# A change to a kernel

A Trainium2 kernel in raw Bass. Each change is traced through the code before it is run; then its result is given, and at the end why.

## The inputs

From the reference program:

~~~python
D_MODEL = 1024
BATCH = 1
SEQ = 1024
DEPTH = 2
DEC_BATCH = 1
DEC_SEQ = 64
PAST_LEN = 256
CHUNK = 64
HEAD_DIM = 64
D_MIX = D_MODEL
RMS_EPS = 1e-6
NEG_INF = -1e30
N_EVEN = (DEPTH + 1) // 2
N_ODD = DEPTH // 2
H_A = (D_MIX // 2) // HEAD_DIM
KVH_A = 2
G_A = H_A // KVH_A
WINDOW = 128
A_LEFT = WINDOW // CHUNK
A_KEEP = min(WINDOW, PAST_LEN)
T5_BUCKETS = 32
T5_MAX_DIST = 128
C_B = D_MIX // 2
H_B = C_B // HEAD_DIM
DECAY_LORA = 64
ICLR_LORA = 64
VRES_LORA = 32
GATE_LORA = 128
LNX_EPS = 64e-5
B_SPLITS = (C_B, DECAY_LORA, C_B, C_B, ICLR_LORA, GATE_LORA)
B_PROJ = sum(B_SPLITS)
H_C = (D_MIX // 2) // HEAD_DIM
C_LEFT = 8
C_KEEP = min(C_LEFT * CHUNK, PAST_LEN)
REL_CLIP = 128
C_D = D_MIX // 2
CONV_W = 31
LN_EPS = 1e-5
D_FF = -(-8 * D_MODEL // (3 * 256)) * 256
E_SPLITS = (H_A * HEAD_DIM, KVH_A * HEAD_DIM, KVH_A * HEAD_DIM, B_PROJ)
O_SPLITS = (H_C * HEAD_DIM, H_C * HEAD_DIM, H_C * HEAD_DIM, 2 * C_D)
E_IN = sum(E_SPLITS)
O_IN = sum(O_SPLITS)
~~~

The reference program's inputs, by name, type and shape:

~~~text
x_prompt: float32 [1, 1024, 1024]
x_sample: float32 [1, 64, 1024]
cache_a_k: float32 [1, 1, 128, 2, 64]
cache_a_v: float32 [1, 1, 128, 2, 64]
state_b_wkv: float32 [1, 1, 8, 64, 64]
state_b_shift: float32 [1, 1, 1792]
cache_c_k: float32 [1, 1, 256, 8, 64]
cache_c_v: float32 [1, 1, 256, 8, 64]
state_d_conv: float32 [1, 1, 30, 512]
norm_mix_g: float32 [2, 1024]
norm_ffn_g: float32 [2, 1024]
norm_final_g: float32 [1024]
t5_table: float32 [32, 8]
w_in_e: float32 [1, 1024, 2560]
w_out_e: float32 [1, 1024, 1024]
a_sink: float32 [1, 8]
b_mu: float32 [1, 1792]
b_w0: float32 [1, 512]
b_w2: float32 [1, 64, 512]
b_a0: float32 [1, 512]
b_a2: float32 [1, 64, 512]
b_g2: float32 [1, 128, 512]
b_kk: float32 [1, 512]
b_ka: float32 [1, 512]
b_rk: float32 [1, 8, 64]
b_lnx_w: float32 [1, 512]
b_lnx_b: float32 [1, 512]
b_v0: float32 [0, 512]
b_v1: float32 [0, 512, 32]
b_v2: float32 [0, 32, 512]
w_in_o: float32 [1, 1024, 2560]
w_out_o: float32 [1, 1024, 1024]
c_rel_table: float32 [1, 8, 257]
d_dw_w: float32 [1, 31, 512]
d_dw_b: float32 [1, 512]
d_ln_g: float32 [1, 512]
d_ln_b: float32 [1, 512]
ffn_w_gate: float32 [2, 1024, 2816]
ffn_w_up: float32 [2, 1024, 2816]
ffn_w_down: float32 [2, 2816, 1024]
~~~

## The kernel

This version passes the check below. Parts that the changes do not touch are left out, as marked.

~~~python
from contextlib import ExitStack
import numpy as np
import concourse.bass as bass
from concourse import mybir
F32 = mybir.dt.float32
F32R = mybir.dt.float32r
ACT = mybir.ActivationFunctionType
ALU = mybir.AluOpType
AX = mybir.AxisListType.X
ds = bass.ds
P = 128
D = 1024
# ... lines 13 to 29 left out
WP = W1 - DEC + P
BLOCKS = 9
WAVE = 3
LEVELS = 6
# ... lines 34 to 43 left out
ZW = UW - (TAPS - 1)
VEC_A, VEC_C = 384, 768
def repeat(eng, start, end, body):
    if end - start <= 1:
        for i in range(start, end):
            body(i)
    else:
        with eng.Fori(start, end) as i:
            body(i)
class Chain:
# ... lines 54 to 63 left out
    def loop(self, start, end, per, body):
        if end - start <= 1:
            for i in range(start, end):
                body(i)
            return
        first = self.n
        with self.eng.Fori(start, end) as i:
            self.extra = (i - start) * per
            body(i)
        assert self.n - first == per, (self.n - first, per)
        self.extra = 0
        self.n = first + per * (end - start)
def trunk(nc, d):
    ctx = ExitStack()
    with ctx:
# ... lines 79 to 113 left out
        def whole(t):
            return t[tuple(slice(None) for _ in t.shape)]
# ... lines 116 to 119 left out
        ident = const("ident", [P, P])
# ... lines 121 to 124 left out
        level_mask = const("level_mask", [P, LEVELS - 1, P])
# ... lines 126 to 138 left out
        at_rt = const("at_rt", [P, 2, WP])
# ... lines 140 to 142 left out
        v_cur = const("v_cur", [P, WP])
# ... lines 144 to 146 left out
        xx = at("xx", [P, 2, 2, WAVE, P], pair0)
        y_sb = at("y_sb", [P, 2, WAVE, P], pair0 + 6144)
        sa = const("sa", [P, 2, WAVE, 4, P])
        y_mid = at("y_mid", [P, W1], cursor[0] - 4 * 2 * WAVE * 4 * P)
        y_var = at("y_var", [P, W1], cursor[0] - 4 * 2 * WAVE * 4 * P + 4 * W1)
        bt_level = const("bt_level", [P, 2, WAVE, P])
        tm = const("tm", [P, WAVE, 4, P])
# ... lines 154 to 159 left out
        bk_hat = const("bk_hat", [P, 2, WAVE * P])
# ... lines 161 to 165 left out
        x0_mask = const("x0_mask", [P, 2, P])
# ... lines 167 to 184 left out
        ln_t = at("ln_t", [P, 4, NT], H0)
        ln_r = at("ln_r", [P, NT], H0 + 4 * tok)
        cursor[0] = hid0
        pick_a = const("pick_a", [P, VEC_A])
        pick_c = const("pick_c", [P, 3, VEC_C])
        table_a = const("table_a", [P, 8])
        table_c = const("table_c", [P, 3, 8])
        vec_sb = const("vec_sb", [P, 2, VEC_C])
        PS = ctx.enter_context(nc.psum_tensor("PS", [P, 8, 512], F32))
        x_home = nc.dram_tensor("x_home", (P, KT, NT), F32, kind="Internal").ap()
        vec_home = nc.dram_tensor("vec_home", (2, 8, VEC_C), F32, kind="Internal")
        names = """first_sums gains_loaded consts_loaded w_loaded0 w_loaded1 w_hi_ready w_lo_ready product_done evac_done
            h_hi_ready h_lo_ready sq_done sum_done stat_done stat_read ms_ready rstd_ready gate_ready
            u_ready hid_ready hid_hi_ready hid_lo_ready dve_chain act_chain pool_chain barrier stored x_saved y_ready
# ... lines 199 to 205 stand in the diff
            p_ready pt_done pt_ev pv_done o_ev sk_ready conv_done z_ready zc_pool_ready
            conv_staged cstate_loaded lnm_done lnc_ready lnv_done lnr_ready lnq_ready lnz_ready silu_ready""".split()
        sm = {n: sem(n) for n in names}
        w_loaded = [sm["w_loaded0"], sm["w_loaded1"]]
        x_loaded = [sem(f"x_loaded{g}") for g in range(NG)]
        stages = [("w_e", 20, KT, 0), ("w_oe", 8, KT, 0)]
        for k0, kn in FFN_GROUPS:
            stages += [("w_gu0", 2 * kn, KT, 2 * k0), ("w_d0", 8, kn, k0)]
        stages += [("w_o", 20, KT, 0), ("w_oo", 8, KT, 0)]
        for k0, kn in FFN_GROUPS:
            stages += [("w_gu1", 2 * kn, KT, 2 * k0), ("w_d1", 8, kn, k0)]
        bases = list(np.cumsum([0] + [s[1] for s in stages]))
        tiles_k = [s[2] for s in stages for _ in range(s[1])]
        n_tiles = int(bases[-1])
# ... lines 220 to 229 left out
        def pe_tile(pe, n, slot, kn, hi, lo, before=None):
# ... lines 231 to 245 left out
        def pe_stage(pe, s, hi, lo, before=None, norm=None, between=None):
# ... lines 247 to 249 left out
            if between:
                between()
# ... lines 252 to 275 left out
        def sp_tile(sp, s, slot, i):
# ... lines 277 to 280 left out
            src = d[name][i + first, :, :, :] if not name.startswith("w_d") else d[name][i, :, first:first + kn, :]
            sp.dma_start(w_raw[slot][:, 0:kn, :], src).then_inc(w_loaded[slot], 16)
# ... lines 283 to 291 left out
        def act_hi(act, j, slot, base, kn):
# ... lines 293 to 295 left out
            act.activation(w_hi[slot][:, 0:kn, :], w_raw[slot][:, 0:kn, :], ACT.Copy).then_inc(sm["w_hi_ready"], 1)
# ... lines 297 to 336 left out
        def act_h(act, norm, h, order):
            for i, g in order:
                c0, cn = GROUPS[g]
                wait_x(act, norm, i, g)
                act.activation(h_hi[:, ds(i, 1), c0:c0 + cn], x[:, ds(i, 1), c0:c0 + cn], ACT.Copy,
# ... lines 342 to 355 left out
        def pool_sq(pool, norm, i, count=1):
            for g, (c0, cn) in enumerate(GROUPS):
# ... lines 358 to 363 left out
                pool.tensor_tensor(sumsq[:, c0:c0 + cn], sumsq[:, c0:c0 + cn], sq_t[:, g, 0:cn],
                                   ALU.add).then_inc(sm["sum_done"], count)
        POOL_SQ = 3
        def dve_first_squares(dve, chain):
            for g, (c0, cn) in enumerate(GROUPS):
                dve.tensor_tensor(rstd[:, c0:c0 + cn], x[:, POOL_SQ, c0:c0 + cn], x[:, POOL_SQ, c0:c0 + cn], ALU.mult)
                n = []
                for i in range(POOL_SQ + 1, KT):
# ... lines 372 to 376 left out
                    n.append(chain.step(dve.tensor_tensor(rstd[:, c0:c0 + cn], rstd[:, c0:c0 + cn], t, ALU.add)))
                chain.wait(n[-1])
            dve.tensor_copy(up_t[:, 0, 0:1], rstd[:, 0:1]).then_inc(sm["first_sums"], 1)
        def dve_rstd(dve, norm):
            for g, (c0, cn) in enumerate(GROUPS):
                n = norm * NG + g
                dve.wait_ge(sm["stat_done"], n + 1)
                dve.tensor_scalar(rstd[:, c0:c0 + cn], PS[:, 6 + n % 2, 0:cn], 1.0 / D, RMS_EPS,
                                  ALU.mult, ALU.add).then_inc(sm["stat_read"], 1)
# ... lines 386 to 408 left out
        def dve_in_even(dve, chain):
# ... lines 410 to 424 left out
            chain(dve.tensor_copy(pb[:, :, 1 + SEQ:2 + SEQ], shift_in[:, :].unsqueeze(2)))
            dve.tensor_copy(shift_out[:, 0, :].unsqueeze(2), pb[:, :, SEQ:SEQ + 1])
            chain(dve.tensor_copy(shift_out[:, 1, :].unsqueeze(2), pb[:, :, PBW - 1:PBW]))
            shifted = []
            for i in range(6):
                for g, (c0, cn) in enumerate(GROUPS):
                    dve_scaled(dve, i + (bases[0] + NPB), i % 2, g, akvq[:, i, c0:c0 + cn])
                for t in range(NPB * i // 6, NPB * (i + 1) // 6):
# ... lines 433 to 435 left out
                    ins = dve.scalar_tensor_tensor(pb[:, t, 1:PBW], shift_t[:, t % 2, :], mu[:, t:t + 1],
                                                   pb[:, t, 1:PBW], ALU.mult, ALU.add)
# ... lines 438 to 504 left out
        def act_hidden(act, s, layer, k0, kn):
            gate = act_gate(act, ACT.Silu, bases[s])
            def work(j, slot):
# ... lines 508 to 510 left out
                for g, (c0, cn) in enumerate(GROUPS):
                    act.wait_ge(sm["hid_ready"], j * NG + (NG * (layer * FT + k0) + g + 1))
                    act.activation(hid_hi[:, ds(j, 1), c0:c0 + cn], hid_t[:, g % 2, 0:cn], ACT.Copy)\
# ... lines 514 to 525 left out
        def dve_residual(dve, s, after=None):
            def pair(j):
                for slot in range(2):
                    i = 2 * j + slot
                    for g, (c0, cn) in enumerate(GROUPS):
                        dve.wait_ge(sm["product_done"], i * NG + (bases[s] * NG + g + 1))
                        dve.tensor_tensor(x[:, ds(i, 1), c0:c0 + cn], PS[:, NG * slot + g, 0:cn],
                                          x[:, ds(i, 1), c0:c0 + cn], ALU.add).then_inc(sm["evac_done"], 1)
# ... lines 534 to 545 left out
        def act_concat(act, layer):
            for i, g in by_group:
                for (a, b), src in concat_source(layer, i, g):
                    ins = act.activation(h_hi[:, i, a:b], src, ACT.Copy)
                ins.then_inc(sm["h_hi_ready"], 1)
        def dve_concat(dve, layer, first):
            for n, (i, g) in enumerate(by_group):
                dve.wait_ge(sm["h_hi_ready"], first + n + 1)
                for (a, b), src in concat_source(layer, i, g):
                    ins = dve.tensor_tensor(h_lo[:, i, a:b], src, h_hi[:, i, a:b].bitcast(F32), ALU.subtract)
                ins.then_inc(sm["h_lo_ready"], 1)
        def block_cols(b):
            return b * P if b < BLOCKS - 1 else W1 - DEC
# ... lines 559 to 562 left out
        halves = [slice(0, HD), slice(HD, P)]
        def over_pairs(loop, between, waves):
            between(0, None)
            def pair(m):
                waves(m)
                between(m + 1, m)
            loop(0, PAIRS - 1, pair)
            waves(PAIRS - 1)
            between(None, PAIRS - 1)
        def rwkv_act(act):
            act.activation(pb[0:HD, 12, 1:PBW], pb[0:HD, 12, 1:PBW], ACT.Tanh).then_inc(sm["squashed"], 1)
            act.activation(pb[:, 13, 1:PBW], pb[:, 13, 1:PBW], ACT.Sigmoid).then_inc(sm["squashed"], 1)
            def between(p, f):
                if p is not None:
# ... lines 577 to 579 left out
                    act.wait_ge(sm["low_done"], 2 * p + 2)
                    act.activation(thirds(at_rt[:, 0, 0:W1]), PS[:, 0:3, 0:G3], ACT.Sigmoid, bias=rc[:, 0:1])\
                       .then_inc(sm["sg_ready"], 1)
                    act.wait_ge(sm["cum_ready"], p + 1)
                    act.activation(at_rt[:, 1, 0:W1], kt_[:, 0:W1], ACT.Exp, scale=-DECAY).then_inc(sm["exp_ready"], 1)
                    act.activation(pinv[:, 0:W1], kt_[:, 0:W1], ACT.Exp, scale=DECAY).then_inc(sm["exp_ready"], 1)
                    act.activation(at_rt[:, 0, 0:W1], at_rt[:, 0, 0:W1], ACT.Exp, scale=-DECAY)\
                       .then_inc(sm["exp_ready"], 1)
                if f is not None:
                    act.wait_ge(sm["var_read"], f + 1)
                    act.activation(y_var[:, :], y_var[:, :], ACT.Ln).then_inc(sm["log_ready"], 1)
                    act.wait_ge(sm["log_ready"], (p if p is not None else PAIRS) + f + 1)
                    act.activation(y_var[:, :], y_var[:, :], ACT.Exp, scale=-0.5).then_inc(sm["vroot_ready"], 1)
                if p is not None:
                    act.wait_ge(sm["ss_read"], p + 1)
# ... lines 595 to 607 stand in the diff
                    for l in range(LEVELS - 1):
                        for h in range(2):
                            act.wait_ge(sm["y_done"], 10 * q + (2 * l + h + 1))
                            act.activation(y_sb[:, h, :, :].rearrange("p b c -> p (b c)"),
                                           PS[:, h, 0:WAVE * P], ACT.Copy).then_inc(sm["ysb_ready"], 1)
                    act.wait_ge(sm["mh_done"], q + 1)
                    for h, r in enumerate(halves):
                        for p in range(2):
# ... lines 616 to 621 stand in the diff
                    ins.then_inc(sm["y_stored"], 1)
            over_pairs(lambda start, end, body: repeat(act, start, end, body), between, waves)
        def rwkv_pool(pool, chain):
            pool.wait_ge(sm["rw_loaded"], 64)
            pool.wait_ge(sm["gated"], 1)
            def between(p, f):
                if p is None:
                    return
                if f is not None:
                    pool.wait_ge(sm["tm_done"], 9 * p)
                pool.tensor_copy(v_cur[:, 0:W1], pb[:, ds(p + 4, 1), 1:PBW].rearrange("p a c -> p (a c)"))\
                    .then_inc(sm["r_staged"], 1)
                pool.tensor_copy(wa2_cur[:, :], wa2[:, ds(p * P, P)]).then_inc(sm["r_staged"], 1)
                pool.tensor_copy(rc[:, :], rw_par[:, ds(p, 1), :].rearrange("p a c -> p (a c)"))\
                    .then_inc(sm["r_staged"], 1)
                pool.wait_ge(sm["r_staged"], 3 * p + 3)
                pool.wait_ge(sm["gated"], p + 1)
                pool.tensor_tensor(rc_end[:, :], rc[:, :], ones[:, 0:9], ALU.mult).then_inc(sm["end_staged"], 1)
                pool.tensor_copy(g2_cur[:, :], g2[:, ds(p * P, P)]).then_inc(sm["end_staged"], 1)
# ... lines 641 to 657 stand in the diff
                                       .broadcast_to([P, 2 * WAVE, P]), ALU.mult).then_inc(sm["mdiag_ready"], 1)
                    for l in range(1, LEVELS - 1):
                        for h in range(2):
                            pool.wait_ge(sm["y_done"], 10 * q + (2 * (l - 1) + h + 1))
# ... lines 662 to 668 stand in the diff
                for g in range(3):
                    last = pe.matmul(PS[:, bank + g, 0:G3], lhs, rhs[rows, g * G3:(g + 1) * G3],
                                     start=True, stop=True)
                return last
            def between(p, f):
                low = pb[:, 12, 1:PBW]
                if f is not None:
                    pe.wait_ge(sm["y_stored"], 3 * f + 4)
                    spread(head_ones[:, :], slice(0, P), at_rt[:, 1, 0:W1], 0).then_inc(sm["mean_done"], 1)
                    pe.wait_ge(sm["s_new"], 17 * f + 17)
                if p is not None:
                    pe.wait_ge(sm["r_staged"], 3 * p + 3)
                    spread(wa2_cur[HD:P, :], halves[1], low, 3).then_inc(sm["low_done"], 1)
                if f is not None:
                    pe.wait_ge(sm["yc_ready"], f + 1)
# ... lines 684 to 686 left out
                if f is not None:
                    spread(head_ones[:, :], slice(0, P), y_var, 3).then_inc(sm["var_done"], 1)
                if p is not None:
                    pe.wait_ge(sm["sg_ready"], 2 * p + 2)
                    pe.wait_ge(sm["ksq_ready"], p + 1)
                    spread(head_ones[:, :], slice(0, P), kt_, 0).then_inc(sm["ss_done"], 1)
                if f is not None:
                    pe.wait_ge(sm["end_staged"], 2 * f + 2)
                    pe.wait_ge(sm["var_read"], f + 1)
                    spread(g2_cur[:, :], slice(0, P), pb[:, 13, 1:PBW], 3).then_inc(sm["zg_done"], 1)
                if p is not None:
                    pe.wait_ge(sm["rk_ready"], p + 1)
                    pe.wait_ge(sm["ss_read"], p + 1)
                    spread(head_ones[:, :], slice(0, P), kk_, 0).then_inc(sm["bonus_done"], 1)
            def waves(m):
# ... lines 702 to 717 stand in the diff
                        pe.wait_ge(sm["sa_ready"], 6 * q + (u + 1))
                        pe.matmul(PS[:, 3 + u % 2, 0:2 * P], bt_[r, cols[b]], at_rt[r, :, cols[b]],
                                  start=True, stop=True)
                        pe.matmul(PS[:, 3 + u % 2, 2 * P:4 * P], kt_[r, cols[b]], at_rt[r, :, cols[b]],
                                  start=True, stop=True)
                        pe.matmul(PS[:, 5 + u % 2, 0:P], at_rt[r, 0, cols[b]], bt_[r, cols[b]],
                                  start=True, stop=True).then_inc(sm["ab_done"], 1)
                pe.wait_ge(sm["tm_ready"], 3 * q + 3)
                pe.wait_ge(sm["sa_ready"], 6 * q + 8)
                for h in range(2):
                    for b in range(WAVE):
                        u = 3 * h + b
                        last = pe.matmul(PS[:, 6, u * HD:(u + 1) * HD], sa[:, h, b, 2, :], tm[:, b, 3, halves[h]],
                                         start=True, stop=True)
# ... lines 732 to 740 stand in the diff
                            last = pe.matmul(PS[:, h, b * P:(b + 1) * P], bt_level[:, h, b, :], xx[:, h, 0, b, :],
                                             start=True, stop=True)
                        last.then_inc(sm["y_done"], 1)
                    for h in range(2):
                        pe.wait_ge(sm["ysb_ready"], 10 * q + (2 * l + h + 1))
                        for b in range(WAVE):
                            if l < LEVELS - 2:
                                pe.matmul(PS[:, 2 + 2 * h, b * P:(b + 1) * P], xx[:, h, 1, b, :], y_sb[:, h, b, :],
                                          start=True, stop=True)
                            last = pe.matmul(PS[:, 3 + 2 * h, b * P:(b + 1) * P], y_sb[:, h, b, :],
                                             xx[:, h, 1, b, :], start=True, stop=True)
                        last.then_inc(sm["xprod_done"], 1)
                pe.wait_ge(sm["akv_ready"], q + 1)
                for h in range(2):
                    pe.wait_ge(sm["xadd"], 10 * q + (8 + h + 1))
                    for b in range(WAVE):
                        pe.matmul(PS[:, h, b * P:b * P + HD], xx[:, h, 1, b, :], tm[:, b, 0, halves[h]],
                                  start=True, stop=True)
                        last = pe.matmul(PS[:, h, b * P + HD:(b + 1) * P], xx[:, h, 1, b, :], akv[:, h, b, :],
                                         start=True, stop=True)
                    last.then_inc(sm["wz_done"], 1)
                pe.wait_ge(sm["wz_ready"], 2 * q + 2)
                for h, r in enumerate(halves):
                    for b in range(WAVE):
                        last = pe.matmul(PS[r, 4, b * P:(b + 1) * P], wz[:, h, b, 0, :], sa[:, h, b, 1, :],
                                         start=True, stop=True)
                last.then_inc(sm["reff_done"], 1)
                for p, rows in enumerate(halves):
                    for h, r in enumerate(halves):
                        for b in range(WAVE):
                            pe.matmul(PS[r, 2 + p, b * P:b * P + HD], wz[rows, h, b, 0, :], tm[rows, b, 1, r],
                                      start=True, stop=True)
                            out = PS[r, 2 + p, b * P + HD:(b + 1) * P]
# ... lines 774 to 779 stand in the diff
                        pe.matmul(out, tm[:, b, 3, r], sa[:, h, b, 3, :], start=b == 0, stop=False,
                                  skip_group_check=True)
                        pe.matmul(out, wz[:, h, b, 1, :], sa[:, h, b, 1, :], start=False, stop=False,
                                  skip_group_check=True)
                steps = 2 * WAVE if w < 2 else 2 * WAVE - 1
                pe.wait_ge(sm["mbd_ready"], q + 1)
                pe.wait_ge(sm["s_init"], q + 1)
                for c in range(steps):
                    if c:
# ... lines 789 to 794 stand in the diff
                    for p in range(2):
                        last = pe.matmul(PS[:, 7, b * P + p * HD:b * P + (p + 1) * HD], s_bd[:, 2 * b + p, :],
                                         r_eff[:, b, halves[p]], start=False, stop=True, skip_group_check=True)
                last.then_inc(sm["yb_done"], 1)
            over_pairs(lambda start, end, body: repeat(pe, start, end, body), between, waves)
        def rwkv_dve(dve, chain):
            for t in (at_rt[:, :, W1:WP], kt_[:, W1:WP], bt_[:, W1:WP], bonus[:, W1:WP], v_cur[:, W1:WP],
                      decay_end[:, :], h_bd[:, :, :]):
                dve.memset(t, 0.0)
            dve.wait_ge(sm["rw_loaded"], 64)
            chain(dve.tensor_scalar(rw_par[:, :, 7:8], rw_par[:, :, 3:4], -1.0, 1.0, ALU.mult, ALU.add))
            dve.memset(s_bd[:, :, :], 0.0).then_inc(sm["gated"], 1)
            dve.memset(wz[:, :, :, :, :], 0.0).then_inc(sm["sa_ready"], 2)
            dve.memset(r_eff[:, :, :], 0.0).then_inc(sm["y_stored"], 1)
            def between(p, f):
                T0, T2, T1 = at_rt[:, 0, 0:W1], at_rt[:, 1, 0:W1], kt_[:, 0:W1]
# ... lines 811 to 815 left out
                if f is not None:
                    dve.wait_ge(sm["mean_done"], f + 1)
                    chain(dve.scalar_tensor_tensor(thirds(y_mid), PS[:, 0:3, 0:G3], -1.0 / HD, thirds(T2),
                                                   ALU.mult, ALU.add))
                    dve.tensor_tensor(y_var[:, :], y_mid[:, :], y_mid[:, :], ALU.mult).then_inc(sm["yc_ready"], 1)
                if p is not None:
                    dve.wait_ge(sm["sg_ready"], 2 * p + 2)
                    for c in range(SEQ // CHUNK + 1):
                        c0 = c * CHUNK if c < SEQ // CHUNK else W1 - DEC
                        n = chain.step(dve.tensor_tensor_scan(kt_[:, c0:c0 + CHUNK], ones[:, 0:CHUNK],
                                                              at_rt[:, 0, c0:c0 + CHUNK], 0.0, ALU.mult, ALU.add))
# ... lines 827 to 830 left out
                if f is not None:
                    dve.wait_ge(sm["var_done"], f + 1)
                    dve.tensor_scalar(thirds(y_var), PS[:, 3:6, 0:G3], 1.0 / HD, LNX_EPS, ALU.mult, ALU.add)\
# ... lines 834 to 841 left out
                if f is not None:
                    dve.wait_ge(sm["vroot_ready"], f + 1)
                    end = chain.step(dve.tensor_tensor(y_mid[:, :], y_mid[:, :], y_var[:, :], ALU.mult))
# ... lines 845 to 847 left out
                if f is not None:
                    dve.wait_ge(sm["end_staged"], 2 * f + 2)
                    chain.wait(end)
                    end = chain.step(dve.tensor_scalar(y_mid[:, :], y_mid[:, :], rc_end[:, 5:6], rc_end[:, 6:7],
                                                       ALU.mult, ALU.add))
# ... lines 853 to 856 left out
                if f is not None:
                    chain.wait(end)
                    end = chain.step(dve.tensor_tensor(y_mid[:, :], y_mid[:, :], tile(f + 4), ALU.add))
                if p is not None:
                    k_step = chain.step(dve.tensor_scalar(T1, T4, rc[:, 3:4], rc[:, 7:8], ALU.mult, ALU.add))
# ... lines 862 to 864 left out
                    k_step = chain.step(dve.tensor_tensor(T1, T1, tile(p), ALU.mult))
                if f is not None:
                    dve.wait_ge(sm["zg_done"], f + 1)
                    chain.wait(end)
                    dve.tensor_tensor(tile_thirds(f + 8), PS[:, 3:6, 0:G3], thirds(y_mid), ALU.mult)\
                       .then_inc(sm["gated"], 1)
                if p is not None:
                    chain.wait(k_step)
                    chain(dve.scalar_tensor_tensor(T5, tile(p + 8), rc[:, 4:5], T1, ALU.mult, ALU.mult))
                    dve.tensor_tensor(T1, T1, T3, ALU.mult).then_inc(sm["rk_ready"], 1)
                    nq = SEQ // CHUNK
                    dve.tensor_copy(decay_end[:, 0:nq].unsqueeze(2),
                                    at_rt[:, 1, 0:SEQ].rearrange("p (n c) -> p n c", c=CHUNK)[:, :, CHUNK - 1:CHUNK])
                    chain(dve.tensor_copy(decay_end[:, nq:nq + 1], at_rt[:, 1, W1 - 1:W1]))
                    chain(dve.tensor_tensor(T2, T2, tile(p + 8), ALU.mult))
# ... lines 880 to 887 stand in the diff
                        ins = dve.tensor_tensor(
                            bk_hat[:, i, blk * P:(blk + n) * P].rearrange("p (a c) -> p a c", c=CHUNK),
# ... lines 890 to 895 stand in the diff
                    dve.wait_ge(sm["y_stored"], 3 * m + (w + 1))
                    dve.wait_ge(sm["s_new"], 17 * m + 6 * w)
                    ins = dve.tensor_copy(s_bd[:, 0, :], s_bd[:, 2 * WAVE, :])
                if w == 2:
                    for r in halves:
                        ins = dve.tensor_copy(s_bd[r, 4, r], state_in[r, ds(m, 1), :].rearrange("p a c -> p (a c)"))
                ins.then_inc(sm["s_init"], 1)
                for h in range(2):
                    for b in range(WAVE):
                        u = 3 * h + b
                        dve.wait_ge(sm["ab_done"], 6 * q + (u + 1))
                        dve.tensor_tensor(sa[:, h, b, :, :], PS[:, 3 + u % 2, :].rearrange("p (a c) -> p a c", a=4),
# ... lines 908 to 913 stand in the diff
                        k0 = 0 if l < LEVELS - 2 else 1
                        dst = xx[:, h, k0:2, :, :].rearrange("p a b c -> p a (b c)")
                        dve.tensor_tensor(dst, PS[:, 2 + 2 * h + k0:4 + 2 * h, 0:WAVE * P], dst, ALU.add)\
                           .then_inc(sm["xadd"], 1)
                for h in range(2):
                    dve.wait_ge(sm["wz_done"], 2 * q + (h + 1))
                    dve.tensor_copy(wz[:, h, :, :, :].rearrange("p b a c -> p (b a c)"), PS[:, h, 0:WAVE * P])\
                       .then_inc(sm["wz_ready"], 1)
                dve.wait_ge(sm["reff_done"], q + 1)
                for blk, n, c0 in wave_runs(w):
# ... lines 924 to 929 stand in the diff
                for r in halves:
                    for p in range(2):
                        ins = dve.tensor_tensor(
                            m_bd[r, p:2 * WAVE:2, r],
                            PS[r, 2 + p, 0:WAVE * P].rearrange("p (b c) -> p b c", b=WAVE)[:, :, 0:HD],
                            m_bd[r, p:2 * WAVE:2, r], ALU.add)
                ins.then_inc(sm["mbd_ready"], 1)
                for c in range(2 * WAVE if w < 2 else 2 * WAVE - 1):
                    dve.wait_ge(sm["s_done"], 17 * m + (6 * w + c + 1))
                    to = 2 * WAVE if w == 2 and c == 3 else c + 1
                    dve.tensor_tensor(s_bd[:, to, :], PS[:, 5, 0:P], h_bd[:, c, :], ALU.add).then_inc(sm["s_new"], 1)
                if w == 2:
                    dve.wait_ge(sm["s_new"], 17 * m + 17)
                    for i, slot in enumerate((2 * WAVE, 2 * WAVE - 1)):
                        for r in halves:
                            dve.tensor_copy(state_out[r, i, ds(m, 1), :].rearrange("p a c -> p (a c)"),
                                            s_bd[r, slot, r]).then_inc(sm["state_ready"], 1)
# ... lines 947 to 953 stand in the diff
            for step in range(UNITS + max(lag for _, lag in parts)):
                for part, lag in parts:
                    if 0 <= step - lag < UNITS:
                        part(step - lag)
        def unit_shape(cfg, b):
            if b < BLOCKS - 1:
                n = min(b + 1, cfg["nb"])
                return P, n, 0, n * P
            return DEC, 0, cfg["cache"], cfg["cache"] * P + DEC
        def att_pe(pe, cfg):
            mem, nb = cfg["mem"], cfg["nb"]
            pe.wait_ge(sm["hk_loaded"], cfg["hk"] + 16 * 10)
            for hd in range(8):
                if hd >= 2:
                    pe.wait_ge(sm["bias_ready"], cfg["bias0"] + hd - 1)
# ... lines 969 to 974 left out
            def token_major_v(m):
                pe.wait_ge(sm["v_staged"], 2 * m + (cfg["v0"] + 2))
                for b in range(BLOCKS):
                    if b % 4 == 0 and b >= 8:
                        pe.wait_ge(sm["vt_ready"], 3 * m + (3 * cfg["v0"] // 2 + b // 4 - 1))
                    last = pe.transpose(PS[:, 4 + (b // 4) % 2, (b % 4) * P:(b % 4 + 1) * P],
                                        mem["vf"][:, b * P:(b + 1) * P], ident[:, :])
# ... lines 982 to 984 left out
            def pair(m):
# ... lines 986 to 989 left out
                def scores(u):
# ... lines 991 to 1000 left out
                    for src, to, width in parts:
                        for c0 in range(0, width, 512):
                            cn = min(512, width - c0)
                            col = to + c0
                            last = pe.matmul(PS[:, base + col // 512, col % 512:col % 512 + cn], q,
                                             src[:, c0:c0 + cn], start=True, stop=True)
                    last.then_inc(sm["sc_done"], 1)
                def turn(u):
# ... lines 1009 to 1013 left out
                    for i in range((width + P - 1) // P):
                        n = min(P, width - i * P)
                        last = pe.transpose(PS[0:n, bank + i // 4, (i % 4) * P:(i % 4 + 1) * P],
                                            mem["s"][:, u % cfg["slots"], i * P:i * P + n], ident[:, :])
# ... lines 1018 to 1041 left out
        def att_act(act, cfg):
            mem = cfg["mem"]
            def token_major_v(m):
                for i in range(3):
# ... lines 1046 to 1048 left out
                    act.activation(mem["vt"][0:rows, 4 * i:4 * i + n, :],
                                   PS[0:rows, 4 + i % 2, 0:n * P].rearrange("p (a c) -> p a c", c=P), ACT.Copy)\
                       .then_inc(sm["vt_ready"], 1)
            def pair(m):
# ... lines 1053 to 1069 left out
                def evac(u):
# ... lines 1071 to 1076 left out
                    for i, n in pieces:
                        ins = act.activation(mem["pt"][:, u % 2, i:i + n, 0:rows],
                                             PS[:, bank + i // 4, 0:n * P].rearrange("p (a c) -> p a c", c=P)[:, :, 0:rows],
                                             ACT.Copy)
                    if width % P:
                        i = whole
                        ins = act.activation(mem["pt"][0:DEC, u % 2, i, 0:rows],
                                             PS[0:DEC, bank + i // 4, (i % 4) * P:(i % 4) * P + rows], ACT.Copy)
# ... lines 1085 to 1089 left out
        def att_pool(pool, cfg, chain):
# ... lines 1091 to 1098 left out
            def pair(m):
                pool.wait_ge(sm["st_done"], UNITS * m + (cfg["unit0"] + 2))
                for h in range(2):
                    pool.tensor_tensor(mem["qz"][:, h, 0:NT], cfg["q"](m),
                                       head_ones[:, h * HD:h * HD + 1].broadcast_to([P, NT]), ALU.mult)\
# ... lines 1104 to 1107 left out
                if not cfg["sink"]:
# ... lines 1109 to 1113 left out
                    for t in range(TAPS - POOL_TAPS, TAPS):
# ... lines 1115 to 1119 left out
                        ins = pool.tensor_tensor(zc_pool[:, :], zc_pool[:, :], tap_pool[:, :], ALU.add)
# ... lines 1121 to 1129 left out
        def att_dve(dve, cfg, chain, taps=None):
# ... lines 1131 to 1148 left out
            def pair(m):
# ... lines 1150 to 1153 left out
                def scores(u):
# ... lines 1155 to 1161 left out
                    for c0 in range(0, width, 512):
                        cn = min(512, width - c0)
                        steps["scores"] = chain.step(dve.scalar_tensor_tensor(
                            mem["s"][0:rows, i, c0:c0 + cn], PS[0:rows, 2 * (u % 2) + c0 // 512, 0:cn],
                            HD ** -0.5, mem["bias"][0:rows, ds(2 * m + h, 1), bias0 + c0:bias0 + c0 + cn]
                            .rearrange("p a c -> p (a c)"), ALU.mult, ALU.add))
# ... lines 1168 to 1180 left out
                def total(u):
# ... lines 1182 to 1184 left out
                    steps["total"] = chain.step(dve.tensor_tensor(st[0:rows, i, 1:2], st[0:rows, i, 1:2],
                                                                  st[0:rows, i, 3:4], ALU.add))
# ... lines 1187 to 1214 left out
            chain.loop(0, PAIRS, cfg["chain"], pair)
        def conv_taps(chain, dve):
# ... lines 1217 to 1219 left out
            def taps(m, part):
                if part is None:
                    chain.wait(last["tap"])
                    dve.wait_ge(sm["zc_pool_ready"], m + 1)
                    dve.tensor_tensor(z_buf[:, ds(m, 1), 0:SEQ].rearrange("p a c -> p (a c)"), zc[:, 0:SEQ],
                                      zc_pool[:, 0:SEQ], ALU.add)
                    dve.tensor_tensor(z_buf[:, ds(m, 1), SEQ:NT].rearrange("p a c -> p (a c)"), zc[:, ZW - DEC:ZW],
                                      zc_pool[:, ZW - DEC:ZW], ALU.add).then_inc(sm["z_ready"], 1)
                    return
                for t in range(DVE_TAPS * part // (2 * UNITS), DVE_TAPS * (part + 1) // (2 * UNITS)):
                    src = u_buf[:, ds(m, 1), t:t + ZW].rearrange("p a c -> p (a c)")
                    if t == 0:
                        ins = dve.tensor_scalar(zc[:, :], src, cc[:, 0:1], cc[:, TAPS:TAPS + 1], ALU.mult, ALU.add)
                    else:
                        chain.wait(last["tap"])
                        ins = dve.scalar_tensor_tensor(zc[:, :], src, cc[:, t:t + 1], zc[:, :], ALU.mult, ALU.add)
# ... lines 1236 to 1240 left out
        def ln_pe(pe):
            for src, bank, done in ((z_buf, 0, sm["lnm_done"]), (ln_t, 4, sm["lnv_done"])):
                for i in range(4):
                    if bank:
                        pe.wait_ge(sm["lnq_ready"], i + 1)
                    for g in range(4):
                        last = pe.matmul(PS[:, bank + g, 0:QN], ones[:, :], src[:, i, g * QN:(g + 1) * QN],
                                         start=i == 0, stop=i == 3)
                last.then_inc(done, 1)
        def ln_dve(dve, chain):
            dve.wait_ge(sm["lnm_done"], 1)
            for i in range(4):
                dve.scalar_tensor_tensor(quarters(z_buf[:, i, :]), PS[:, 0:4, 0:QN], -1.0 / 512,
                                         quarters(z_buf[:, i, :]), ALU.mult, ALU.add).then_inc(sm["lnc_ready"], 1)
            dve.wait_ge(sm["lnv_done"], 1)
            dve.tensor_scalar(quarters(ln_r[:, :]), PS[:, 4:8, 0:QN], 1.0 / 512, LN_EPS, ALU.mult, ALU.add)\
# ... lines 1257 to 1274 left out
        cfg_a = dict(nb=2, cache=1, mem=mem_a, sink=True, unit0=0, hk=0, bias0=0, q0=0, v0=0, chain=54,
                     slots=6, lag=2, turns=2, shared_v=True,
                     keys=lambda m, c0, cn: akvq[:, 0, c0:c0 + cn], kslot=lambda m: slice(0, 1),
# ... lines 1278 to 1288 left out
        def _(sp):
# ... lines 1290 to 1295 left out
            for name, t in (("ones", ones), ("pick_a", pick_a), ("pick_c", pick_c), ("table_a", table_a),
                            ("table_c", table_c), ("mu", mu), ("shift_in", shift_in), ("rw_par", rw_par),
                            ("ident", ident), ("flip", flip), ("head_ones", head_ones), ("sa_mask", sa_mask),
                            ("level_mask", level_mask), ("conv_par", conv_par), ("sink", sink)):
# ... lines 1300 to 1308 left out
            for t, name in ((wa2, "wa2"), (g2, "g2"), (x0_mask, "x0_mask"), (state_in, "state_in")):
# ... lines 1310 to 1315 left out
            def attention_loads(mem, which, nb, length, kc, vc):
                for hd in range(8):
                    src = bass.AP(tensor=vec_home, offset=(which * 8 + hd) * VEC_C, ap=[[1, P], [1, nb * P]])
                    sp.dma_start(mem["hankel"][:, hd, :], src).then_inc(sm["hk_loaded"], 16)
# ... lines 1320 to 1353 left out
        def _(pe):
# ... lines 1355 to 1365 left out
            pe_stage(pe, 0, h_hi, h_lo, h_groups_first(pe, 0), norm=0, between=bias_values)
# ... lines 1367 to 1542 left out
def shape_constants():
# ... lines 1544 to 1546 left out
    before, upto = same & (s < t), same & (s <= t)
    c = {"ident": np.eye(P), "flip": np.eye(P)[::-1], "ones": np.ones((P, P)), "head_ones": s // HD == t // HD,
# ... lines 1549 to 1551 left out
    c["level_mask"] = np.stack([off_diagonal(2 ** l) for l in range(1, LEVELS)], 1)
    c["x0_mask"] = np.stack([off_diagonal(1).T, off_diagonal(1)], 1)
# ... lines 1554 to 1568 left out
def lay_out(a):
    f = {}
    cols = rwkv_columns()
    heads = np.concatenate([np.arange(h * HD, (h + 1) * HD) for h in HEAD_ORDER])
    f["x"] = feature_major(np.concatenate([a["x_prompt"][0], a["x_sample"][0]], 0))
    f["w_e"] = weight_tiles(a["w_in_e"][0][:, np.concatenate([768 + cols, np.arange(512, 768), heads])])
# ... lines 1575 to 1585 left out
    f["mu"] = a["b_mu"][0][cols].reshape(NPB, P).T
    f["shift_in"] = a["state_b_shift"][0, 0][cols].reshape(NPB, P).T
# ... lines 1588 to 1593 left out
    f["sink"] = np.broadcast_to(a["a_sink"][0][HEAD_ORDER], (P, 8))
# ... lines 1595 to 1612 left out
def kernel(**inputs):
# ... lines 1614 to 1624 left out
    def token_major(t):
        return t.transpose(2, 1, 0).reshape(t.shape[2], -1)
    y = token_major(r["out_y"])
    akv = [r["out_akv"][:, i].T.reshape(192, 2, HD) for i in range(2)]
    ckv = [token_major(r["out_ckv"][:, 4 * i:4 * i + 4]).reshape(576, 8, HD) for i in range(2)]
# ... lines 1630 to 1632 left out
    conv = [token_major(r["out_conv"][:, :, i]) for i in range(2)]
# ... lines 1634 to 1638 left out
~~~

## The check

Each version is built for the chip and then run in the instruction-level simulator with its race detector on. The run must end, and the outputs must be finite and agree with the reference within bounds. A version can fail by a data race, a semaphore race, a deadlock, NaN or inf, wrong values, a read of memory that it has not written, or a refusal by the build. The simulator fills memory that was never written with NaN and refuses most reads of bytes that still belong to an earlier tile.

## Change 1, to the kernel above

~~~diff
--- before.py
+++ after.py
@@ -199,7 +199,7 @@
             vec_done vec_copied vec_stored
             rw_loaded squashed r_staged low_done sg_ready cum_ready exp_ready ksq_ready
             ss_done ss_read log_ready root_ready end_staged var_read rk_ready bonus_done prep_ready hat_ready tm_done tm_ready ab_done sa_ready
-            x_init bt_ready y_done ysb_ready xprod_done xadd akv_done akv_ready wz_done wz_ready reff_done
+            x_init x_init1 bt1_ready bt_ready y_done ysb_ready xprod_done xadd akv_done akv_ready wz_done wz_ready reff_done
             r_ready mh_done mdiag_ready hbd_ready mbd_ready s_init s_done s_new yb_done y_stored mean_done
             yc_ready var_done vr_ready vroot_ready zg_done gated state_ready
             hk_loaded hk_done bias_ready q_staged v_staged vtr_done vt_ready sc_done st_done max_ready exp_done
@@ -595,13 +595,16 @@
                     act.activation(kt_[:, 0:W1], kt_[:, 0:W1], ACT.Ln).then_inc(sm["log_ready"], 1)
                     act.wait_ge(sm["log_ready"], 1 if f is None else p + f + 2)
                     act.activation(kt_[:, 0:W1], kt_[:, 0:W1], ACT.Exp, scale=-0.5).then_inc(sm["root_ready"], 1)
+            def token_major(q):
+                for blk in range(WAVE):
+                    act.wait_ge(sm["tm_done"], 3 * q + (blk + 1))
+                    act.activation(tm[:, blk, :, :], PS[:, blk, :].rearrange("p (a b) -> p a b", a=4),
+                                   ACT.Copy).then_inc(sm["tm_ready"], 1)
             def waves(m):
                 for w in range(3):
                     q = 3 * m + w
-                    for blk in range(WAVE):
-                        act.wait_ge(sm["tm_done"], 3 * q + (blk + 1))
-                        act.activation(tm[:, blk, :, :], PS[:, blk, :].rearrange("p (a b) -> p a b", a=4),
-                                       ACT.Copy).then_inc(sm["tm_ready"], 1)
+                    if w == 0:
+                        token_major(q)
                     act.wait_ge(sm["akv_done"], q + 1)
                     act.activation(akv[:, :, :, :].rearrange("p h b c -> p (h b c)"), PS[:, 6, 0:6 * HD],
                                    ACT.Copy).then_inc(sm["akv_ready"], 1)
@@ -616,6 +619,8 @@
                             act.activation(h_bd[r, p:2 * WAVE:2, r],
                                            PS[r, 2 + p, 0:WAVE * P].rearrange("p (b c) -> p b c", b=WAVE)[:, :, HD:P],
                                            ACT.Copy).then_inc(sm["hbd_ready"], 1)
+                    if w < 2:
+                        token_major(q + 1)
                     act.wait_ge(sm["yb_done"], q + 1)
                     for blk, n, c0 in wave_runs(w):
                         ins = act.activation(at_rt[:, 1, c0:c0 + n * P], PS[:, 7, blk * P:(blk + n) * P], ACT.Copy)
@@ -641,17 +646,16 @@
             def waves(m):
                 for w in range(3):
                     q = 3 * m + w
-                    for h in range(2):
-                        pool.wait_ge(sm["sa_ready"], 6 * q + (2 + (3 if h == 0 else 6)))
-                        pool.tensor_tensor(bt_level[:, h, :, :], sa[:, h, :, 0, :],
-                                           level_mask[:, 0:1, :].broadcast_to([P, WAVE, P]), ALU.mult)\
-                            .then_inc(sm["bt_ready"], 1)
-                        chain(pool.tensor_tensor(xx[:, h, 1, :, :], sa[:, h, :, 0, :],
-                                                 x0_mask[:, 1:2, :].broadcast_to([P, WAVE, P]), ALU.mult))
-                        pool.tensor_tensor(xx[:, h, :, :, :].rearrange("p a b c -> p (a b) c"),
-                                           xx[:, h, :, :, :].rearrange("p a b c -> p (a b) c"),
-                                           ident[:, :].unsqueeze(1).broadcast_to([P, 2 * WAVE, P]), ALU.add)\
-                            .then_inc(sm["x_init"], 1)
+                    pool.wait_ge(sm["sa_ready"], 6 * q + 5)
+                    pool.tensor_tensor(bt_level[:, 0, :, :], sa[:, 0, :, 0, :],
+                                       level_mask[:, 0:1, :].broadcast_to([P, WAVE, P]), ALU.mult)\
+                        .then_inc(sm["bt_ready"], 1)
+                    chain(pool.tensor_tensor(xx[:, 0, 1, :, :], sa[:, 0, :, 0, :],
+                                             x0_mask[:, 1:2, :].broadcast_to([P, WAVE, P]), ALU.mult))
+                    pool.tensor_tensor(xx[:, 0, :, :, :].rearrange("p a b c -> p (a b) c"),
+                                       xx[:, 0, :, :, :].rearrange("p a b c -> p (a b) c"),
+                                       ident[:, :].unsqueeze(1).broadcast_to([P, 2 * WAVE, P]), ALU.add)\
+                        .then_inc(sm["x_init"], 1)
                     pool.wait_ge(sm["y_stored"], q + 1)
                     pool.tensor_tensor(m_bd[:, :, :], ident[:, :].unsqueeze(1).broadcast_to([P, 2 * WAVE, P]),
                                        decay_end[:, 2 * WAVE * w:2 * WAVE * (w + 1)].unsqueeze(2)
@@ -662,7 +666,7 @@
                             pool.tensor_tensor(bt_level[:, h, :, :], sa[:, h, :, 0, :],
                                                level_mask[:, l:l + 1, :].broadcast_to([P, WAVE, P]), ALU.mult)\
                                 .then_inc(sm["bt_ready"], 1)
-            over_pairs(lambda start, end, body: chain.loop(start, end, 6, body), between, waves)
+            over_pairs(lambda start, end, body: chain.loop(start, end, 3, body), between, waves)
         def rwkv_pe(pe):
             pe.wait_ge(sm["squashed"], 2)
             def spread(lhs, rows, rhs, bank):
@@ -702,16 +706,24 @@
                 pe.wait_ge(sm["gated"], m + 1)
                 for w in range(3):
                     wave(m, w)
+            def token_major(w, b, half):
+                cols = slice(block_cols(WAVE * w + b), block_cols(WAVE * w + b) + P)
+                sources = [at_rt[:, 0, cols], bk_hat[:, 0, b * P:(b + 1) * P],
+                           bk_hat[:, 1, b * P:(b + 1) * P], v_cur[:, cols]]
+                for i in (2 * half, 2 * half + 1):
+                    last = pe.transpose(PS[:, b, i * P:(i + 1) * P], sources[i], ident[:, :])
+                if half:
+                    last.then_inc(sm["tm_done"], 1)
             def wave(m, w):
                 q = 3 * m + w
                 cols = [slice(block_cols(WAVE * w + b), block_cols(WAVE * w + b) + P) for b in range(WAVE)]
-                pe.wait_ge(sm["hat_ready"], q + 1)
-                pe.wait_ge(sm["y_stored"], q + 1)
-                for b in range(WAVE):
-                    for i, src in enumerate([at_rt[:, 0, cols[b]], bk_hat[:, 0, b * P:(b + 1) * P],
-                                             bk_hat[:, 1, b * P:(b + 1) * P], v_cur[:, cols[b]]]):
-                        last = pe.transpose(PS[:, b, i * P:(i + 1) * P], src, ident[:, :])
-                    last.then_inc(sm["tm_done"], 1)
+                if w == 0:
+                    pe.wait_ge(sm["hat_ready"], q + 1)
+                    for b in range(WAVE):
+                        token_major(0, b, 0)
+                        token_major(0, b, 1)
+                else:
+                    pe.wait_ge(sm["s_new"], 17 * m + 6 * w)
                 for h, r in enumerate(halves):
                     for b in range(WAVE):
                         u = 3 * h + b
@@ -732,9 +744,12 @@
                 last.then_inc(sm["akv_done"], 1)
                 for l in range(LEVELS - 1):
                     for h in range(2):
-                        pe.wait_ge(sm["bt_ready"], 10 * q + (2 * l + h + 1))
+                        if l or not h:
+                            pe.wait_ge(sm["bt_ready"], 9 * q + (1 if l == 0 else 2 * l + h))
                         if l == 0:
-                            pe.wait_ge(sm["x_init"], 2 * q + (h + 1))
+                            pe.wait_ge(sm["x_init1"] if h else sm["x_init"], q + 1)
+                            if h:
+                                pe.wait_ge(sm["bt1_ready"], q + 1)
                         else:
                             pe.wait_ge(sm["xadd"], 10 * q + (2 * (l - 1) + h + 1))
                         for b in range(WAVE):
@@ -774,6 +789,7 @@
                             pe.matmul(out, tm[rows, b, 1, r], wz[rows, h, b, 1, :], start=True, stop=False)
                             last = pe.matmul(out, tm[rows, b, 2, r], tm[rows, b, 3, r], start=False, stop=True)
                 last.then_inc(sm["mh_done"], 1)
+                pe.wait_ge(sm["y_stored"], q + 1)
                 for b in range(WAVE):
                     for h, r in enumerate(halves):
                         out = PS[r, 7, b * P:(b + 1) * P]
@@ -789,6 +805,10 @@
                         pe.wait_ge(sm["s_new"], 17 * m + (6 * w + c))
                     pe.matmul(PS[:, 5, 0:P], m_bd[:, c, :], s_bd[:, c, :], start=True, stop=True)\
                       .then_inc(sm["s_done"], 1)
+                    if w < 2:
+                        if c == 0:
+                            pe.wait_ge(sm["hat_ready"], q + 2)
+                        token_major(w + 1, c // 2, c % 2)
                 pe.wait_ge(sm["s_new"], 17 * m + (6 * w + 5))
                 pe.wait_ge(sm["r_ready"], q + 1)
                 for b in range(WAVE):
@@ -880,8 +900,7 @@
                     dve.wait_ge(sm["bonus_done"], p + 1)
                     chain(dve.tensor_tensor(tile_thirds(p + 4), PS[:, 0:3, 0:G3], thirds(v_cur[:, 0:W1]), ALU.mult))
                     dve.wait_ge(sm["gated"], p + 1)
-            def wave(m, w):
-                q = 3 * m + w
+            def hats(w):
                 for blk, n, c0 in wave_runs(w):
                     ends = decay_end[:, 2 * (WAVE * w + blk):2 * (WAVE * w + blk + n)]
                     for i, src in enumerate((bt_, kt_)):
@@ -890,6 +909,10 @@
                             src[:, c0:c0 + n * P].rearrange("p (a c) -> p a c", c=CHUNK),
                             ends.unsqueeze(2).broadcast_to([P, 2 * n, CHUNK]), ALU.mult)
                 ins.then_inc(sm["hat_ready"], 1)
+            def wave(m, w):
+                q = 3 * m + w
+                if w == 0:
+                    hats(0)
                 if w == 0:
                     ins = dve.memset(s_bd[:, 0, :], 0.0)
                 else:
@@ -908,6 +931,16 @@
                                           sa_mask[:, :, :], ALU.mult)
                         dve.tensor_tensor(xx[:, h, 0, b, :], PS[:, 5 + u % 2, 0:P], x0_mask[:, 0, :],
                                           ALU.mult).then_inc(sm["sa_ready"], 1)
+                dve.wait_ge(sm["sa_ready"], 6 * q + 8)
+                chain(dve.tensor_tensor(xx[:, 1, 1, :, :], sa[:, 1, :, 0, :],
+                                        x0_mask[:, 1:2, :].broadcast_to([P, WAVE, P]), ALU.mult))
+                dve.tensor_tensor(xx[:, 1, :, :, :].rearrange("p a b c -> p (a b) c"),
+                                  xx[:, 1, :, :, :].rearrange("p a b c -> p (a b) c"),
+                                  ident[:, :].unsqueeze(1).broadcast_to([P, 2 * WAVE, P]), ALU.add)\
+                   .then_inc(sm["x_init1"], 1)
+                dve.tensor_tensor(bt_level[:, 1, :, :], sa[:, 1, :, 0, :],
+                                  level_mask[:, 0:1, :].broadcast_to([P, WAVE, P]), ALU.mult)\
+                   .then_inc(sm["bt1_ready"], 1)
                 for l in range(LEVELS - 1):
                     for h in range(2):
                         dve.wait_ge(sm["xprod_done"], 10 * q + (2 * l + h + 1))
@@ -924,6 +957,8 @@
                     ins = dve.tensor_tensor(r_eff[:, blk:blk + n, :].rearrange("p b c -> p (b c)"),
                                             PS[:, 4, blk * P:(blk + n) * P], at_rt[:, 1, c0:c0 + n * P], ALU.add)
                 ins.then_inc(sm["r_ready"], 1)
+                if w < 2:
+                    hats(w + 1)
                 dve.wait_ge(sm["mh_done"], q + 1)
                 dve.wait_ge(sm["mdiag_ready"], q + 1)
                 dve.wait_ge(sm["hbd_ready"], 4 * q + 4)
@@ -947,7 +982,7 @@
             def waves(m):
                 for w in range(3):
                     wave(m, w)
-            over_pairs(lambda start, end, body: chain.loop(start, end, 33, body), between, waves)
+            over_pairs(lambda start, end, body: chain.loop(start, end, 36, body), between, waves)
         UNITS = 2 * BLOCKS
         TURN_CREDIT = 6
         def in_turn(*parts):
~~~

### Trace

1. The diff, in order.
- Names: `x_init1` and `bt1_ready` are added.
- ACT: the `tm` evacuation (banks 0-2) becomes `token_major(q)`. It runs at w=0, and for q+1 after the `h_bd` copies when w<2.
- Pool: only the h=0 start of `bt_level` and `xx` is kept, and the chain goes from 6 to 3.
- PE: transposes run up front only at w=0, otherwise inside the state chain. The `y_stored` wait moves to before the bank 7 matmuls, an `s_new` wait is added, and the `bt_ready` and `x_init` counts change.
- DVE: `hats(w)` fills `bk_hat`, and wave w+1 is filled after `r_eff`. The h=1 start of `xx` and `bt_level` moves here, and the chain goes from 33 to 36.

2. Counts.
- Pool gives `bt_ready` 1 + 4·2 = 9 a wave. PE waits for 9q+1 at l=0,h=0, for 9q+2 at l=1,h=0 (the second increment), and for 9q+9 at l=4,h=1. Each matches.
- `x_init`, `x_init1` and `bt1_ready` are one a wave, waited at q+1.
- `tm_done` stays 3 a wave: `if half` fires at c=1,3,5, and three times at w=0. Pool's `9*p` wait still means nine a pair.
- `hat_ready` is one a wave. Wave q=0 waits for 1, then 2 inside its chain. Wave 1 waits for 3 inside its chain. Wave 2 waits for none. Pair 1 has q=3 and waits for 4 after three increments, so it needs the fourth.
- Pool has one `chain(` a wave, 3 a pair, and its printed `between` has none. DVE gains one a wave, 33+3=36. The assert in `loop` holds.

3. Do the early transposes overwrite banks 0-2 while they are being read? In wave q, banks 0 and 1 held the W/Z products, read by DVE before `wz_ready`, and PE waited for 2q+2. Bank 2 held M and H. ACT reads H and gives `hbd_ready`. DVE waits `4 * q + 4`, reads M and gives `mbd_ready`. PE waits for q+1 of that before c=0. The first transpose therefore follows every reader.

4. Do the evacuations meet PE in a bank? At c=0,1 bank 0 is filled and `tm_done` rises. ACT reads bank 0 while PE writes banks 1, 5, 2 and 7. In the next wave PE writes only banks 3-6 until `pe.wait_ge(sm["tm_ready"], 3 * q + 3)`. Banks 0 and 1 are reused after that line.

5. Does ACT overwrite `tm` too soon? PE reads `tm` of wave q last in the bank 7 matmuls. The transposes come later on PE, and the Trainium skill's TensorE page says MATMULs start and complete in program order. So `tm_done` for q+1 implies those reads are over.

6. Transpose inputs. `hats(w+1)` overwrites `bk_hat` after `reff_done` q+1. PE issued wave q's transposes before that matmul, so its reads are complete. The new data is waited for by `hat_ready` q+2. `at_rt[:, 0]` and `v_cur` hold still during a pair; pool renews `v_cur` only after `tm_done` 9p. `kt_`, `bt_` and the padding columns were written by DVE before the hats.

7. What did the removed `y_stored` wait close?
- Bank 7: ACT reads y of wave q-1, and the new `y_stored` q+1 wait stands before the first bank 7 matmul. The initial memset gives 1, so q+1 means wave q-1 is stored.
- `at_rt[:, 1]`: ACT stores wave w's columns while PE reads wave w+1's. Wave 0 has 0..383, wave 1 has 384..767, wave 2 has 768..1151. They are disjoint.
- `r_eff` in wave q+1 is written after its `reff_done`, behind the old yb matmuls in PE order.
- `s_bd`: DVE keeps its own `y_stored` wait of 3m+w+1 for w>0. For w=0 PE's `between` waits 3f+4 before `mean_done`, which DVE awaits.
- `m_bd`: pool keeps `y_stored` q+1 before its write.

8. `h_bd` in wave q+1 is written by ACT after `mh_done`. Could DVE still be reading `h_bd[:, 5, :]` of wave q? PE now waits `s_new` 17m+6w at the start: 6 for wave 1, 12 for wave 2. Both cover the last step. The same line frees bank 5 before `PS[:, 5 + u % 2, 0:P]`. Across pairs, 17f+17 does so.

9. The new DVE block at q=0: `sa_ready` is 2 from the memset plus 6, so waiting for 8 covers all of `sa` and `xx[:, 1, 0]`. The half `xx[:, 1, 1]` is written by the chained product, which waits before the in-place add. Every byte read was written. Old readers of `xx` on PE ended before `ab_done` of this wave. All operands are SBUF, fp32, starting at partition 0, so no quadrant question arises.

10. `bt_level[:, 1]` now has two writers. DVE writes level 0. Pool writes level 1 after `y_done` 10q+2, and PE gave that only after `bt1_ready`. Pool's level 4 write of the previous wave precedes `bt_ready` 9q+9, `y_done`, then `xprod_done`, which DVE waited for. Both directions are ordered. Within a pair `sa` is rewritten only after the next `ab_done`, past pool's last read.

11. Are `level_mask` and `ident` loaded for DVE? They sit in the same load list as `sa_mask`, which DVE already reads; the wait is left out, so its value is not shown. `x0_mask` is covered by `rw_loaded` 64.

12. Cycle search. PE at c=0 needs `hat_ready` q+2, which DVE issues before `mbd_ready`. ACT waits `tm_done` up to c=5, which needs only `s_new` from DVE, and DVE's chain needs nothing more from ACT. ACT then takes `yb_done`. PE's wait for `y_stored` of wave q-1 needs only ACT to finish that copy. At l=0,h=1 PE needs DVE's new block, which depends on `ab_done` issued earlier. No cycle appears.

13. Accumulation. Bank 7 partial sums stay open while transposes write banks 0-2. The Trainium skill's PSUM page limits `first_mm` clearing to the output's own bank, so the sums stand. The four transposes in one bank never accumulate.

14. At a pair start the banks 0-2 used by `between` were last read by DVE for the bonus, before `hats(0)`, and `hat_ready` follows.

15. No fault is found. The riskiest new access is PE's transposes into bank 2 during the state chain, closed by `mbd_ready` q+1 standing behind `hbd_ready`. The remaining doubt is the unseen constant-load wait. The forecast is a pass.

Verdict before the run: it passes the check (chance of passing: 90 in 100).

### Result

The version passed the check.

## Why change 1 passed

A near version failed with a data race:

~~~text
PsumBankConflict: PSUM bank conflict (core 0): DVE READ(PS) and the earlier PE WRITE(PS) both use PSUM bank 5, partitions 0-31, and nothing orders them: the earlier instruction is PE instruction #1678 and engine DVE is only synchronized with PE instructions through #1667.
Prior Instruction I-1625 :  PE Matmult out=[dt.float32@PS_set+2560:[[4096, 128], [1, 128]]] in=[dt.float32@bt__90_set+384:[[1153, 64], [1, 128]], dt.float32@at_rt_88_set+384:[[2306, 64], [1, 128]]] start_tensor_calc=True stop_tensor_calc=True tile_size=(64, 128) tile_position=(0, 0)  update:S[ab_done]++1
[cut]
~~~

From that version to this one:

~~~diff
--- before.py
+++ after.py
@@ -723,4 +723,6 @@
                         token_major(0, b, 0)
                         token_major(0, b, 1)
+                else:
+                    pe.wait_ge(sm["s_new"], 17 * m + 6 * w)
                 for h, r in enumerate(halves):
                     for b in range(WAVE):
~~~

The weak place is PSUM bank 5 between two waves. The last chain step of a wave leaves its product there, and DVE reads it in `dve.tensor_tensor(s_bd[:, to, :], PS[:, 5, 0:P], h_bd[:, c, :], ALU.add)`. PE itself waits only for `17 * m + (6 * w + 5)` before its output matmuls, so the sixth addition of waves 0 and 1 is not covered. The next wave's opening matmuls include the one into `PS[:, 5 + u % 2, 0:P]`, which is bank 5 at u=0.

Before the change, `hat_ready` q+1 covered it: DVE issued those hats after the previous wave's chain. Now `hats(w + 1)` comes before that chain. The added `pe.wait_ge(sm["s_new"], 17 * m + 6 * w)` restores the order, at 6 and 12 in pair 0.

The near version lacks only that line. Its message shows a PE write at element 2560 = 5 · 512, updating `ab_done`, with operands at column 384, which is block 3, the first of wave 1. The DVE read is not named; it is likely the sixth addition of wave 0. The message states the rule: two engines used one bank and partitions unordered. The Trainium skill's PSUM page calls such an overlap a hardware error on the chip (not run).

The trace in hindsight. The forecast was right. Step 8 decided it: it put the new `s_new` wait against the last state step and said that it "frees bank 5", the very place where the near version fails. It did not say that `hat_ready` had covered this before the hats moved. Step 15 ranked bank 2 as riskiest, while the near run points at bank 5.

Step 7 has a false number: "wave 2 has 768..1151". The message's row of 1153 gives W1 = 1153 + 64 - 128 = 1089, so block 8 starts at 1025, and the wave has 768..1023 and 1025..1152. The waves stay disjoint.

Step 11 rested on a left-out load wait; the pass settles that doubt for the checker.

To carry over. When a producer's work moves ahead of a loop on its engine, list what its semaphore also proved about earlier reads on that engine. Here the last PSUM read of the wave needed its own wait before the next wave reused the bank.
